# A change to a kernel

A Trainium2 kernel in raw Bass. Each change is traced through the code before it is run; then its result is given, and at the end why.

## The inputs

From the reference program:

~~~python
D_MODEL = 1024
BATCH = 1
SEQ = 256
DEPTH = 2
MEM_LEN = 256
EPS = 1e-6
Q_BLOCK = 128
A_HEADS = 8
A_QK_DIM = 64
A_V_DIM = 2 * A_QK_DIM
A_WIDTH = A_HEADS * A_V_DIM
B_WIDTH = D_MODEL // 2
CONV_W = 3
C_HEADS = 12
C_DIM = 128
C_WIDTH = C_HEADS * C_DIM
X_HEADS = 4
X_DIM = 128
X_WIDTH = X_HEADS * X_DIM
EVEN_MIX = A_WIDTH + B_WIDTH + X_WIDTH
ODD_MIX = C_WIDTH + X_WIDTH
EVEN_IN = 4 * A_WIDTH + 4 * B_WIDTH + 2 * X_WIDTH
ODD_IN = 4 * C_WIDTH + C_HEADS + 2 * X_WIDTH
DEPTH_2 = 1
GRID_W = 64
CTX_LEN = 256
HEAD_DIM = 64
ATTN_HEADS = 8
ATTN_KV_HEADS = 2
GQA_GROUP = ATTN_HEADS // ATTN_KV_HEADS
RET_HEADS = 8
ATTN_WIDTH = ATTN_HEADS * HEAD_DIM
KV_WIDTH = ATTN_KV_HEADS * HEAD_DIM
RET_WIDTH = RET_HEADS * HEAD_DIM
MIX_WIDTH = ATTN_WIDTH + RET_WIDTH
IN_PROJ_WIDTH = ATTN_WIDTH + 2 * KV_WIDTH + 4 * RET_WIDTH
FFN_HIDDEN = -(-8 * D_MODEL // (3 * 256)) * 256
N_MOD = 6
QBLOCK = 128
RET_CHUNK = 128
ROPE_BASE = 10000.0
ATTN_SCALE = HEAD_DIM ** -0.5
def setup_inputs(seed=0):
    out = dict(first_inputs(seed))
    for name, value in second_inputs(seed + 1).items():
        if name != "x":
            out[name + "_2"] = value
    return out
def setup_inputs(seed=0):
    import zlib
    import numpy as np
    out = dict(_drawn_inputs(seed))
    spreads = {}
    factors = {'e_norm_g': 3.112,
     'e_a_q_norm_g': 8.0,
     'e_a_k_norm_g': 8.0,
     'e_a_out_norm_g': 7.789,
     'e_b_conv_b': 8.0,
     'e_x_q_norm_g': 8.0,
     'e_x_k_norm_g': 8.0,
     'e_mem_norm_g': 8.0,
     'o_norm_g': 8.0,
     'o_c_q_norm_g': 8.0,
     'o_c_k_norm_g': 8.0,
     'o_x_q_norm_g': 8.0,
     'o_x_k_norm_g': 8.0,
     'o_mem_norm_g': 8.0,
     'g_post_mix_2': 200.0,
     'g_pre_ffn_2': 86.31,
     'g_post_ffn_2': 190.879,
     'q_norm_g_2': 64.0,
     'k_norm_g_2': 64.0,
     'ctx_2': 3.382,
     'c_ctx_2': 3.86,
     'b_mod_2': 8.0,
     'g_pre_mix_2': 8.0,
     'ret_decay_fwd_2': 8.0,
     'ret_decay_bwd_2': 8.0}
    for name, (base, spread) in spreads.items():
        noise = np.random.default_rng([zlib.crc32(name.encode()), seed]).standard_normal(out[name].shape)
        drawn = base * np.exp(spread * noise) if base else spread * noise
        out[name] = __import__('jax').numpy.asarray(drawn.astype(out[name].dtype))
    for name, factor in factors.items():
        out[name] = (out[name] * factor).astype(out[name].dtype)
    return out
~~~

## The kernel

This version passes the check below. Parts that the changes do not touch are left out, as marked.

~~~python
import math
from contextlib import ExitStack
import numpy as np
import concourse.bass as bass
from concourse import mybir
F32 = mybir.dt.float32
F32R = mybir.dt.float32r
ACT = mybir.ActivationFunctionType
ALU = mybir.AluOpType
AX = mybir.AxisListType
P = 128
D = 1024
T = 256
# ... lines 14 to 17 left out
PAIRK, PW = 4, 256
RAWK = 2
RAW_SLOTS, SPLIT_SLOTS, LEAD = 6, 4, 3
# ... lines 21 to 39 left out
    pos = np.arange(T).reshape(NT, P).T.astype(np.float32)
    parts["expo"] = np.concatenate([pos + 1, T - pos, T - 1 - pos, pos], axis=1)
    at, out = 0, []
# ... lines 43 to 59 left out
    def __init__(self, kind, panel=None, sub=None, h=None, src=None, dst=None, waits=(), xn=None, ready=None,
                 key=None, scale=None, bias=None, half=None, tile=None, gs=None, c=None, h_evac=None, gate=None,
                 gate_tile=None, tiles=None, prev_s=None, part=None, what=None, after=0, rows=0, chunk=None,
                 u=None, ctx=None, prev=None, mod_read=None, bias_done=None, which=None, mod_sb=None,
                 v_evac=None, g=None, rope_done=None, qfb=None, prev_o=None, qkT_sb=None, m_ready=None,
                 am_ready=None, ret_sb=None, gate_ready=None, first=None, sq_ready=None, both=False, summed=None, q=0):
        self.kind, self.on, self.free = kind, {}, {}
        self.panel, self.sub, self.h, self.src, self.dst, self.waits = panel, sub, h, src, dst, waits
        self.xn, self.ready, self.key, self.scale, self.bias, self.half = xn, ready, key, scale, bias, half
        self.tile, self.gs, self.c, self.h_evac, self.gate = tile, gs, c, h_evac, gate
        self.gate_tile, self.tiles, self.prev_s, self.part = gate_tile, tiles, prev_s, part
        self.what, self.after, self.rows, self.chunk, self.u, self.ctx = what, after, rows, chunk, u, ctx
# ... lines 72 to 74 left out
        self.gate_ready, self.first, self.sq_ready = gate_ready, first, sq_ready
        self.both, self.summed, self.q = both, summed, q
# ... lines 77 to 90 left out
        self.gain, self.rows, self.part, self.base, self.kT_sb = gain, rows, part, base, kT_sb
# ... lines 92 to 94 left out
class Plan:
    def __init__(self):
        self.steps = []
# ... lines 98 to 108 left out
        self.pos = 0
# ... lines 110 to 123 left out
        st = Step(kind, **kw)
# ... lines 125 to 127 left out
        st.free[bank] = self.busy.get(bank)
        self.busy[bank] = (by, st.on[by])
    def next_acc(self, st, by):
        st.acc = self.acc_uses % 2
# ... lines 132 to 160 left out
    def parts(self, pan, first, end):
        subk = PAIRK if pan.orient == "pair" else SUBK
        for k0 in range(first, end, subk):
# ... lines 164 to 169 left out
            if pan.src in self.src:
                turned, per = self.src[pan.src]
                waits.append(("rt_lo", turned - per + (k0 + nk) * per // KT))
            if pan.src == "y":
                waits.append(("y_ready", max(self.tile_ready[k] for k in range(k0, k0 + nk))))
# ... lines 175 to 221 left out
    def at(self, pos, make, rank=0):
        self.later.setdefault(max(pos, self.pos), []).append((rank, len(self.steps), make))
# ... lines 224 to 230 left out
        st = self.step("rows_norm", src=src, dst=dst, waits=waits, both=both, summed=summed)
# ... lines 232 to 239 left out
    def transposed(self, norm, key, scale, bias=None, pos=None, banks=("s0", "s1", "tp", "o")):
# ... lines 241 to 264 left out
        st = self.step("fold_stat", which=which, src=src, waits=loaded)
# ... lines 266 to 282 left out
    def transposed_by_k(self, xn, ready, key, scale, bias, pull=()):
        banks = ("s0", "s1", "tp", "o")
        self.fresh = 2
        st = self.step("rows_T0", xn=xn, ready=ready[0])
# ... lines 287 to 289 left out
        for j, b in enumerate(banks):
            turned.append(self.step("rows_T1", xn=xn, ready=ready[1], q=j))
            self.tick(turned[j], "rt_ps")
            turned[j].bank = b
        for k in range(KT):
            st = self.step("rows_Tk", key=key, scale=scale, bias=bias, q=k)
            st.on["rt_ps"] = turned[k % 4].on["rt_ps"]
            self.tick(st, "rt_hi", "rt_lo")
            st.bank = banks[k % 4]
            if bias is None:
                self.busy[st.bank] = ("rt_lo", st.on["rt_lo"])
            else:
                st.ready_cols = self.count["mcol_done"]
                self.uses(st, "scr", "rt_lo")
                self.busy[st.bank] = ("rt_hi", st.on["rt_hi"])
# ... lines 305 to 319 left out
    def turn_tile(self, t, xn, ready):
        for j, b in enumerate(("s0", "s1", "tp", "o")):
            st = self.step("rows_turn", xn=xn, ready=ready, part=t, q=j)
            if t == 0:
                st.free[b] = self.busy.get(b)
            else:
                self.tick(st, "rt_ps")
                self.turned[j] = st
            st.bank = b
    def take(self, k, key, scale, bias, both):
        st = self.step("rows_take", q=k, key=key, scale=scale, bias=bias, both=both)
        turned = self.turned[k % 4]
        st.on["rt_ps"], st.bank = turned.on["rt_ps"], turned.bank
        self.tick(st, "rt_hi", "rt_lo")
        st.ready_cols = self.count["mcol_done"]
        self.busy[st.bank] = ("rt_lo", st.on["rt_lo"])
        self.src[key] = st.on["rt_lo"], KT
    def mix_rows(self, ends, t, which, mod_sb, beside=None):
        st = Step("mix_rows", part=t, summed=ends, which=which, mod_sb=mod_sb)
        st.apart = beside is not None
# ... lines 340 to 342 left out
        else:
            self.steps.append(st)
# ... lines 345 to 349 left out
        if st.apart:
            self.step("mix_squares", first=st)
            beside[1]()
            self.steps.append(st)
        return st
    def mix_add(self, rows, halves=1):
        st = self.step("mix_add", part=rows.part, first=rows)
        st.halves = halves
        self.tick(st, *["post_done"] * halves)
        return st
    def row_stat(self, part, src, *waits):
        st = self.step("row_stat", part=part, src=src, waits=waits)
# ... lines 362 to 364 left out
    def row_scale(self, stat, dst, dve=(0,), act=(1,)):
        st = self.step("row_scale", part=stat.part, first=stat, dst=dst)
        st.dve, st.act = dve, act
# ... lines 368 to 373 left out
    def head(self, h, pos, gap=4, first_late=0):
# ... lines 375 to 377 left out
        kind = h.type
# ... lines 379 to 394 left out
        def f3(part=0):
            st = self.step("PT", h=h, part=part)
# ... lines 397 to 421 left out
        def due(at, make, rank=0):
            if pos is not None:
# ... lines 424 to 431 left out
    def grouped(self, pos, q, lat):
# ... lines 433 to 448 left out
        def transposes(x, part):
            st = x.pt[part] = self.step("g_PT", h=x, part=part)
# ... lines 451 to 463 left out
        def beside(n):
# ... lines 465 to 472 left out
            if self.put_off:
                self.steps.append(self.put_off.pop(0))
# ... lines 475 to 498 left out
    def load(self, what, after=0, rows=0, rows_lo=0):
        st = self.step("load", what=what, after=after, rows=rows)
        st.rows_lo = rows_lo
        self.tick(st, "loaded_" + what)
        return st
    def mod(self, pos, chunk, ctx=False, gap=2):
        pos = max(pos, self.pos)
        stride = 2 if ctx else 1
        def read(k):
            st = self.step("mod", chunk=chunk, u=k // RAWK, part=k % RAWK, ctx=ctx, prev=self.count.get("mod_read", 0),
                           after=self.count.get("mod_ps", 0), rows=self.count.get(f"mod_row{chunk % 2}", 0))
            self.tick(st, "mod_read")
            done.append(st.on["mod_read"])
# ... lines 512 to 522 left out
        def rows(out):
            st = self.step("mod_row", first=out)
            self.tick(st, f"mod_row{chunk % 2}")
            self.chunks.append(chunk)
# ... lines 527 to 534 left out
    def mod_turn(self, pos, which, chunks):
        def turn():
            assert set(chunks) <= set(self.chunks)
            st = self.step("mod_turn", which=which, rows=[(f"mod_row{i}", 16 * self.count[f"mod_row{i}"]) for i in range(2)])
            self.tick(st, "turn_ps", "mcol_done")
            self.uses(st, "tp", "mcol_done")
            self.at(self.pos + 1, lambda: self.step("mod_cols", which=which, first=st), -2)
        self.at(max(pos, self.pos), turn, 2)
    def gate_row(self, pos, chunk):
        def rows():
# ... lines 545 to 548 left out
            self.chunks.append(chunk)
# ... lines 550 to 555 left out
def make_plan(stop=None):
    pl = Plan()
    def heads(kind, g, evs, base, n, tile0, gap=4, first_late=0, **kw):
# ... lines 559 to 564 left out
    for k in range(KT):
        if k % 2 == 0:
            pl.step("pull")
        pl.tick(pl.step("x_part", scale=ROW["e_norm"], q=k), "rt_hi", "rt_lo")
    pl.src["x"] = pl.count["rt_lo"], KT
    pl.fresh = 4
# ... lines 571 to 598 left out
    ch = pl.panel(W, 4096, CW, "x", "conv_h", "col")
    pl.memory_parts(ROW["o_mem"], [b - 8, b - 7, b - 4, b - 3])(lambda: pl.load("x", rows_lo=pl.count["rt_lo"]))
    pl.panel(W, 4608, CW, "x", "conv_c", "col", h_evac=ch.on["conv_ev"])
    for k in range(3):
        pl.at(pl.pos + k, lambda k=k: pl.step("conv_taps", q=k), 1)
    pl.panel(W, 5120, CW, "x", "conv_b", "col")
    b_evac = pl.count["conv_ev"]
    pl.at(pl.pos + 1, lambda: pl.step("conv_mul", v_evac=b_evac), 1)
    ev = pl.panel(W, 5632, CW, "x", "conv_z", "col", tile=8)
    def conv_out():
        st = pl.step("conv", gate=ev.on["gate_ready"])
# ... lines 610 to 616 stand in the diff
    if stop == 1:
        pl.flush()
        pl.step("store")
        return finish(pl)
    st = pl.norm_rows("h", "gates", both=True, summed=outs)
    evs = [pl.panel("o_w_mem_kv", 0, CW, "side", "norm", gs=128, dst=("g1", 1))]
    pl.transposed(st, "x", ROW["o_norm"])
    evs.append(pl.panel("o_w_mem_kv", CW, CW, "side", "copy", dst=("g1", 2)))
    pl.tile_ready = {}
    W = "o_w_in"
    pl.panel(W, 6144, 12, "x", "forget", "row")
    def forget_turn():
        st = pl.step("forget_turn")
# ... lines 630 to 634 left out
        st = pl.step("forget_sum")
# ... lines 636 to 639 left out
    evs.append(pl.panel(W, 6156, CW, "x", "norm", gs=128, dst=("g1", 0)))
# ... lines 641 to 646 left out
        st = pl.norm_rows("g2", "g2", ("loaded_ctx", 16))
        pl.transposed(st, "side", "ctx_A", "ctx_B", pos=[pl.pos + n for n in (3, 4, 6, 7)], banks=("s0", "o", "s0", "s1"))
    for g in range(3):
# ... lines 650 to 656 left out
        evs.append(pl.panel(W, 1536 + CW * g, CW, "x", "norm", gs=128, dst=(buf, 1)))
        evs.append(pl.panel(W, 3072 + CW * g, CW, "x", "copy", dst=(buf, 2)))
# ... lines 659 to 668 left out
    pl.load("post_mix", after=pl.count["o_ps"], rows=pl.count["rt_ps"])
# ... lines 670 to 686 left out
    st = pl.norm_rows("h", "gates", both=True, summed=[o.panel.ev for o in outs])
# ... lines 688 to 693 left out
    pl.tile_ready = {}
    q = pl.panel(V, 0, CW, "x", "normrope")
    pl.panel(V, 1792, CW, "side", "copy", dst=("g2", 1))
    v_evac = pl.count["v_evac"]
    def ctx_state():
        st = pl.step("ctx_state", v_evac=v_evac)
        pl.tick(st, "state_ps", "state_sb")
        pl.uses(st, "o", "state_sb")
    pl.at(pl.pos + 2, ctx_state)
    side_done = len(pl.subs)
    def decay(n):
        if n >= 2:
            pl.tick(pl.step("ret_two", h=n - 2), "m_ready")
        if n < 8:
# ... lines 708 to 715 stand in the diff
        st = pl.step("gqa_kT", ready=[("rope_done", lat.on["rope_done"])])
        pl.tick(st, "kT_ps", "kT_sb", "g_kT")
        pl.uses(st, "tp", "kT_sb")
    pl.at(pl.pos + 1, gqa_kT)
    pl.grouped(pl.pos + 2, q, lat)
    rq = [pl.panel(V, 768, CW, "x", "rope", dst=("g1", 0), put_off=True),
          pl.panel(V, 1280, CW, "x", "rope", dst=("g1", 1), put_off=True)]
    ret_out = retention(pl, rq, pl.pos + 4)
    rq.append(pl.panel(V, 1792, CW, "x", "copy", dst=("g1", 2)))
    assert not pl.put_off and not pl.amid
    pl.panel(V, 2304, CW, "x", "gate", "col", tile=4, heads_first=True)
# ... lines 727 to 737 left out
    pl.tile_ready = {}
    pl.group_last(3)
    rows, add, stat, scaled = {}, {}, {}, {}
# ... lines 741 to 746 left out
    add[0] = pl.mix_add(rows[0], halves=2)
# ... lines 748 to 752 left out
    add[1] = pl.mix_add(rows[1], halves=2)
# ... lines 754 to 758 left out
    pl.fresh = 2
# ... lines 760 to 767 left out
    for j in range(0, FFN, PW):
        slot = j // PW % 4 * 2
        a = pl.panel("w_ffn_in", j, PW, "x", "ffa", "pair", tile=slot)
        pl.panel("w_ffn_in", FFN + j, PW, "x", "ffb", "pair", gate_tile=slot, gate=a.on["gate_ready"],
                 tiles=list(range(j // P, (j + PW) // P)))
    outs = []
    for c in range(2):
        outs.append(pl.panel("w_ffn_out", c * CW, CW, "y", ("mix", "end")[c], kts=FFN // P, c=c, which=1, mod_sb=4))
# ... lines 776 to 780 left out
def retention(pl, rq, pos):
    turned, queries, scores, out = {}, {}, {}, {}
    def ret_q():
        st = pl.step("ret_q", rope_done=pl.count["rope_done"])
        pl.tick(st, "qfb_ready")
        queries["ready"] = st.on["qfb_ready"]
    def turn(n):
# ... lines 788 to 790 left out
    def beside(n):
        if 0 < n < 4:
            turn(n)
# ... lines 794 to 809 left out
        st = pl.step("ret_back", h=n, first=out[n])
# ... lines 811 to 813 left out
        st = pl.step("ret_norm", half=half, ret_sb=pl.count["ret_sb"])
        pl.tick(st, "ret_mid", "sq_ready", "ms_ready", "rstd_ready", "rn_ready")
        pl.uses(st, "scr", "sq_ready")
    def ret_out(half):
        st = pl.step("ret_out", half=half, gate_ready=pl.gated[4])
        st.on["rn_ready"] = half + 1
        pl.tick(st, "rt_ps", "ytmp_ready", "yhi_ready", "y_ready")
# ... lines 821 to 825 left out
    pl.at(pos - 1, lambda: turn(0), 3)
# ... lines 827 to 833 left out
PASSABLE = ("sub", "split", "load_mem", "load_mem_t", "fold_stat", "mem_part", "gate_scale", "setup", "row_out", "row_in", "setup_gains", "rows_T", "evac_norm", "evac_copy", "evac_gate", "evac_conv_h", "evac_conv_c", "evac_conv_b",
            "evac_conv_z", "qkT", "scores", "PT", "pv", "oT", "forget_rows", "mod", "mod_out", "mod_take", "mod_row", "mod_turn", "gate_rows", "gate_spread", "gate_add", "load", "g_q", "gqa_kT", "g_scores", "g_exps", "g_norm", "g_PT", "g_pv", "ret_arg", "ret_exp", "ret_two", "kfb", "forget_turn", "rope_tables", "mod_cols", "conv_taps", "conv_mul", "conv", "evac_ffa", "evac_ffb")
def late_halves(steps):
    out, held = [], []
    for st in steps:
        if st.kind == "split":
            out.append(st)
            held = [(n - 1, kind, x) for n, kind, x in held]
        rest = []
        for n, kind, x in held:
            needed = st.kind not in PASSABLE and not (st.kind == "rows_norm" and not st.both) \
                or (st.kind in ("PT", "oT") and x.h and x.h is st.h)
            if n == 0 or needed:
                out.append(Step(kind, first=x))
            else:
                rest.append((n, kind, x))
        held = rest
        if st.kind != "split":
            out.append(st)
        if st.kind == "evac_norm" or (st.kind == "rows_norm" and not st.both):
            held.append((1 if st.kind == "evac_norm" and st.panel.w == "o_w_mem_kv" else 2, "late_half", st))
        elif st.kind == "scores":
            held += [(1, "late_exp", st), (1, "late_half", st)]
        elif st.kind == "evac_ffa":
            held += [(1, "late_half", st), (2, "late_two", st)]
        elif st.kind == "evac_ffb":
            held += [(1, "late_half", st), (2, "late_two", st), (3, "late_three", st)]
        elif st.kind == "evac_normrope":
            held += [(1, "late_half", st), (2, "late_two", st), (3, "late_three", st)]
        elif st.kind == "conv" or (st.kind == "evac_rope" and not st.panel.put_off) \
                or (st.kind == "pv" and st.h.type == "A"):
            held.append((1, "late_half", st))
    return out + [Step(kind, first=x) for _, kind, x in held]
def finish(pl):
    out = []
    n = len(pl.subs)
    made = 0
    def split():
        nonlocal made
# ... lines 873 to 885 stand in the diff
        out.append(st)
    out = late_halves(out)
    raws = []
    for st in out:
        if st.kind == "split":
            sub = st.sub
            if sub.k0 % RAWK == 0:
                nk = max(sub.nk, min(RAWK, sub.panel.kts - sub.k0))
                raws.append(Load(len(raws), sub.panel.w, sub.k0 * P, nk, sub.panel.col, sub.panel.ncols, None))
                sub.panel.load = raws[-1]
# ... lines 896 to 898 left out
        elif st.kind == "mod":
            if st.part == 0:
                mod_load = Load(len(raws), "w_mod", st.u * RAWK * P, RAWK, st.chunk * CW, CW, None)
                raws.append(mod_load)
            st.raw = mod_load
            st.raw.read = ("mod_read", st.on["mod_read"])
    pl.steps, pl.raws = out, raws
# ... lines 906 to 908 left out
sq_ready ms_ready rstd_ready rows_ready rows_act rt_ps rt_hi rt_lo qk_evac v_evac tanh_ready gate_ready
# ... lines 910 to 914 left out
post_done t0_done mcol_done gains_ready lam_in lam_exp tanh_c lg_exp dec_arg dec_exp setup_pool gate_ps gate_sb logf_a
taps_done dve_chain act_chain pool_chain stored""".split()
def program(nc, w, out, stop=None):
    first_c, ret_c, rope_c = constants()
    pl = make_plan(stop)
    ctx = ExitStack()
    with ctx:
        place = [(nc.sbuf_base + 31) // 32 * 32]
        def sb(name, shape, dtype=F32, at=None):
            off = place[0] if at is None else at
            t = nc.alloc_sbuf_tensor_at(name, shape, dtype, offset=off)
            if at is None:
# ... lines 927 to 952 left out
        scr = sb("scr", [P, 1024])
# ... lines 954 to 989 left out
        def grp(name, part):
            return groups[name][:, part * 1024:(part + 1) * 1024]
        def const(name, a=0, b=None):
            at, n = CONST[name]
            return cst[:, at + a:at + (n if b is None else b)]
# ... lines 995 to 1012 left out
        ropes = {n: g2[:, 2048 + 256 * i:2304 + 256 * i].rearrange("p (c t d) -> p c t d", c=2, t=NT)
                 for i, n in enumerate(("ret", "q", "k"))}
# ... lines 1015 to 1027 left out
        spsum = ctx.enter_context(nc.psum_tensor("spsum", [P, 2, CW], F32))
        tp = ctx.enter_context(nc.psum_tensor("tp", [P, CW], F32))
        opsum = ctx.enter_context(nc.psum_tensor("opsum", [P, CW], F32))
        S = {n: ctx.enter_context(nc.semaphore(n)) for n in SEMS}
# ... lines 1032 to 1035 left out
        def bank_of(name):
            b = {"s0": spsum[:, 0, :], "s1": spsum[:, 1, :], "tp": tp[:, :], "o": opsum[:, :]}[name]
            return b.rearrange("p (k t) -> p k t", t=T)
# ... lines 1039 to 1044 left out
        def slab(buf, slot, k0, nk, n):
            if nk == PAIRK:
                return buf[:, slot, :, :].rearrange("p k n -> p (k n)").rearrange("p (k n) -> p k n", n=PW)
            return buf[:, slot, k0:k0 + nk, 0:n]
# ... lines 1049 to 1053 left out
        def scale_cols(key):
            if isinstance(key, int):
                return cols[:, key:key + 8]
            return {"mix_A": mcol["mix_A"][:, :], "ctx_A": mcol["ctx_A"][:, :], "ffn_A": mcol["ffn_A"][:, :],
                    "mix_B": modc[:, 0, 0:8], "ctx_B": modc[:, 1, 0:8], "ffn_B": modc[:, 0, 24:32]}[key]
# ... lines 1059 to 1092 left out
        def _(pe):
            mm, tr = nc.tensor.matmul, nc.tensor.transpose
            def wait(pair):
                if pair:
                    pe.wait_ge(S[pair[0]], pair[1])
            def tok_tile(s, t, ks=range(SUBK)):
                pan, slot = s.panel, s.i % SPLIT_SLOTS
                o = acc[:, 2 * pan.acc + t, 0:pan.ncols]
                for k in ks:
                    hi, lo = operand(pan.src, s.k0 + k)
                    a, z = s.first and k == 0, s.last and k == s.nk - 1
                    hi, lo = hi[:, t * P:(t + 1) * P], lo[:, t * P:(t + 1) * P]
                    mm(o, hi, whi[:, slot, k, 0:pan.ncols], start=a, stop=False)
                    mm(o, hi, wlo[:, slot, k, 0:pan.ncols], start=False, stop=False)
                    last = mm(o, lo, whi[:, slot, k, 0:pan.ncols], start=False, stop=z)
                return last
            def col_tile(s, c, k):
                pan, slot = s.panel, s.i % SPLIT_SLOTS
                o = acct(pan.acc)[:, c, :]
                hi, lo = operand(pan.src, s.k0 + k)
                a, z = s.first and k == 0 and c % 2 == 0, s.last and k == s.nk - 1
                wh, wl = (t[:, slot, k, c * P:(c + 1) * P] for t in (whi, wlo))
                mm(o, wh, hi, start=a, stop=False, skip_group_check=True)
                mm(o, wl, hi, start=False, stop=False, skip_group_check=True)
                return mm(o, wh, lo, start=False, stop=z, skip_group_check=True)
            def sub(st):
# ... lines 1119 to 1125 left out
                slot = s.i % SPLIT_SLOTS
# ... lines 1127 to 1141 left out
                elif pan.orient == "tok" and s.by_k:
# ... lines 1143 to 1146 left out
                elif pan.orient == "tok":
                    for t in range(NT):
                        last = tok_tile(s, t)
                elif pan.orient == "row":
                    for k in range(s.nk):
                        hi, lo = operand(pan.src, s.k0 + k)
                        o, a, z = acc[0:pan.ncols, 2 * pan.acc, 0:T], s.first and k == 0, s.last and k == s.nk - 1
                        wh, wl = (x[:, slot, k, 0:pan.ncols] for x in (whi, wlo))
                        mm(o, wh, hi, start=a, stop=False)
                        mm(o, wl, hi, start=False, stop=False)
                        last = mm(o, wh, lo, start=False, stop=z)
                elif pan.orient == "pair":
                    for k in range(s.nk):
                        wait(s.by_k[k] if s.by_k else None)
                        kk, a, z = s.k0 + k, s.first and k == 0, s.last and k == s.nk - 1
                        for c in range(PW // P):
                            o = acc[:, 2 * pan.acc + c, :]
                            wh, wl = (slab(x, slot, 0, PAIRK, PW)[:, k, c * P:(c + 1) * P] for x in (whi, wlo))
# ... lines 1165 to 1173 left out
            def rows_T(st):
# ... lines 1175 to 1177 left out
                bank = bank_of(st.bank)
# ... lines 1179 to 1183 left out
                last.then_inc(S["rt_ps"], 1)
# ... lines 1185 to 1193 left out
            def rows_T0(st):
                for b in ("s0", "s1", "tp", "o"):
                    wait(st.free[b])
                for k in range(KT):
                    if k % 4 == 0:
                        wait(st.ready[k // 4])
                    tr(bank_of(("s0", "s1", "tp", "o")[k % 4])[:, k // 4, 0:P], rows_of[st.xn][:, 0, k * P:(k + 1) * P], ident)
            def rows_turn(st):
                wait(st.free.get(st.bank))
                ts = slice(st.part * P, (st.part + 1) * P)
# ... lines 1204 to 1207 left out
                if st.part == 1:
                    last.then_inc(S["rt_ps"], 1)
            def rows_T1(st):
# ... lines 1211 to 1214 left out
                last.then_inc(S["rt_ps"], 1)
# ... lines 1216 to 1243 left out
            def PT(st):
# ... lines 1245 to 1251 left out
                for i, b in enumerate(blocks):
                    last = tr(tp[:, i * P:(i + 1) * P], b, ident)
                last.then_inc(S["PT_ps"], 1)
            def pv(st):
# ... lines 1256 to 1265 left out
                elif h.type == "C":
# ... lines 1267 to 1347 left out
            def g_PT(st):
                x = st.h
                pe.wait_ge(S["g_p"], x.norm.on[("g_p0", "g_p")[st.part]])
                wait(st.free["tp"])
                for k in range(4):
                    last = tr(tp[:, k * P:(k + 1) * P], gp[x.n % 2][:, st.part, k * P:(k + 1) * P], ident)
# ... lines 1354 to 1366 left out
            def gqa_kT(st):
# ... lines 1368 to 1370 left out
                for i, k in enumerate((ctx_k[:, 0, :], ctx_k[:, 1, :], lat_k[:, 0, :], lat_k[:, 1, :])):
# ... lines 1372 to 1418 left out
            def ret_out(st):
# ... lines 1420 to 1425 left out
                last.then_inc(S["rt_ps"], 1)
            does = {"sub": sub, "setup": setup, "rows_T": rows_T, "rows_T0": rows_T0, "warm": warm, "warm_first": warm_first, "rows_T1": rows_T1, "rows_turn": rows_turn, "qkT": qkT_, "scores": scores, "PT": PT, "pv": pv,
                    "oT": oT, "mod_out": mod_out, "mod_turn": mod_turn, "gate_rows": gate_rows, "forget_turn": forget_turn, "forget_sum": forget_sum, "ctx_state": ctx_state,
                    "gqa_kT": gqa_kT, "g_q": g_q, "g_scores": g_scores, "g_PT": g_PT, "g_pv": g_pv,
                    "ret_T": ret_T, "ret_T2": ret_T2, "ret_scores": ret_scores, "ret_pv": ret_pv, "ret_back": ret_back,
                    "ret_out": ret_out}
            for st in pl.steps:
# ... lines 1433 to 1435 left out
        def _(act):
# ... lines 1437 to 1441 left out
            def wait(pair):
                if pair and pair[1] > 0:
                    act.wait_ge(S[pair[0]], pair[1])
            def link(ins):
                chain[0] += 1
                ins.then_inc(S["act_chain"], 1)
                act.wait_ge(S["act_chain"], chain[0])
            def raises(ins, st, name):
                ins.then_inc(S[name], 1)
# ... lines 1451 to 1469 left out
            def rows_norm(st):
                if st.summed is None:
                    before_squares(st)
                    for t in range(NT):
# ... lines 1474 to 1476 left out
                        ins = f(scr[:, :], rows_of[st.src][:, t, :], ACT.Square, accum_out=stat(st, 0)[:, t:t + 1])
                        if t == 0:
                            link(ins)
                    ins.then_inc(S["sq_ready"], 1)
# ... lines 1481 to 1485 left out
            def rows_T(st):
                hi = (xhi if st.key == "x" else shi)[:, 2 * st.q:2 * st.q + 2, :]
                wait(("rt_ps", st.on["rt_ps"]))
                a = scale_cols(st.scale)
                if st.bias is None:
                    for k in range(2):
                        kk = 2 * st.q + k
                        last = f(hi[:, k, :], bank_of(st.bank)[:, k, :], ACT.Copy, scale=a[:, kk:kk + 1])
                    last.then_inc(S["rt_hi"], 1)
                    return
                wait(("mcol_done", st.ready_cols))
                b = scale_cols(st.bias)
                tmp = scr[:, st.q % 2 * CW:st.q % 2 * CW + CW].rearrange("p (k t) -> p k t", t=T)
                for dst in (hi, tmp):
                    if dst is tmp:
                        wait(st.free["scr"] if st.q == 0 else ("rt_lo", st.on["rt_lo"] - 2))
                    for k in range(2):
                        kk = 2 * st.q + k
                        last = f(dst[:, k, :], bank_of(st.bank)[:, k, :], ACT.Identity, scale=a[:, kk:kk + 1],
                                 bias=b[:, kk:kk + 1])
                last.then_inc(S["rt_hi"], 1)
            def fold_stat(st):
                before_squares(st)
                for t in range(NT):
                    act.wait_ge(S[st.waits[t % len(st.waits)]], 16)
                    ins = f(scr[:, :], rows_of[st.src][:, t, :], ACT.Square, accum_out=stat(st, 0)[:, t:t + 1])
                    if t == 0:
                        link(ins)
                ins.then_inc(S["sq_ready"], 1)
            def x_part(st):
# ... lines 1516 to 1518 left out
                f(xhi[:, k, :], x_t[:, k, :], ACT.Copy, scale=scale_cols(st.scale)[:, k:k + 1]).then_inc(S["rt_hi"], 1)
            def mem_part(st):
                a = scale_cols(st.scale)
# ... lines 1522 to 1524 left out
                last.then_inc(S["rt_hi"], 1)
            def rows_Tk(st):
                k = st.q
                hi = (xhi if st.key == "x" else shi)[:, k, :]
                a, x = scale_cols(st.scale)[:, k:k + 1], bank_of(st.bank)[:, k // 4, :]
                wait(("rt_ps", st.on["rt_ps"]))
                if st.bias is None:
                    if k >= 4:
                        wait(("rt_lo", st.on["rt_lo"] - 4))
                    f(hi, x, ACT.Copy, scale=a).then_inc(S["rt_hi"], 1)
# ... lines 1535 to 1544 stand in the diff
                k = st.q
                a, b = (scale_cols(x)[:, k:k + 1] for x in (st.scale, st.bias))
                x = bank_of(st.bank)[:, k // 4, :]
                wait(("rt_ps", st.on["rt_ps"]))
                wait(("mcol_done", st.ready_cols))
                if k >= 4:
                    wait(("rt_lo", st.on["rt_lo"] - 4))
                ins = f(xhi[:, k, :], x, ACT.Identity, scale=a, bias=b)
                if st.both:
                    ins = f(shifted[:, k, :], x, ACT.Identity, scale=a, bias=b)
                ins.then_inc(S["rt_hi"], 1)
# ... lines 1556 to 1560 left out
            def squares(st):
                for i, x in enumerate(st.summed):
                    if st.apart and i == 0:
                        wait(("v_evac", st.on["v_evac"] - 1))
                    if st.part == 0:
# ... lines 1566 to 1570 left out
                    f(scr[:, x.c * CW:(x.c + 1) * CW], acc2(x.acc)[:, st.part, :], ACT.Square,
                      accum_out=mixsq[:, x.c, st.part:st.part + 1]).then_inc(S["sq_ready"], 1)
            def row_stat(st):
                wait(st.free["scr"])
                n = len(st.waits)
                for i, pair in enumerate(st.waits):
                    wait(pair)
                    c = slice(i * D // n, (i + 1) * D // n)
                    f(scr[:, c], rows_of[st.src][:, st.part, c], ACT.Square, accum_out=stat(st, 0)[:, i:i + 1])\
                        .then_inc(S["sq_ready"], 1)
            def row_scale(st):
                for c in st.act:
                    wait(("rstd_ready", st.first.on["rstd_ready"]))
                    src, dst = (rows_of[x][:, st.part, c * CW:(c + 1) * CW] for x in (st.first.src, st.dst))
# ... lines 1585 to 1629 left out
            def forget_log(st):
                wait(("logf_a", 1))
                link(f(fe[:, :, :], fe[:, :, :], ACT.Exp))
                f(fe[:, :, :], fe[:, :, :], ACT.Ln, bias=1.0).then_inc(S["logf_e"], 1)
# ... lines 1634 to 1643 left out
            def late_exp(st):
# ... lines 1645 to 1647 left out
                if h.type in "AC":
                    for half in range(2 if h.type == "A" else 1):
                        for t in range(NT):
# ... lines 1651 to 1653 left out
                            last = f(p, p, ACT.Exp, bias=nmx[:, i:i + 1], accum_out=rsum[:, i:i + 1])
                else:
                    wait(("PT_ps", st.prev_pt))
                    for t in range(NT):
                        last = f(pbuf[:, t * T:(t + 1) * T], spsum[:, h.n % 2, t * T:(t + 1) * T], ACT.Exp, bias=nmx[:, t:t + 1], accum_out=rsum[:, t:t + 1])
# ... lines 1659 to 1664 left out
            def pv(st):
                h = st.h
                if h.type == "A":
                    wait(("on_ready", st.on["on_ready"] - 1))
                    wait(("o_ps", st.on["o_ps"]))
                    for t in range(NT):
                        at = slice(t * P, (t + 1) * P)
                        ins = f(pv_sq[:, at], opsum[:, at], ACT.Square, accum_out=stat(st, 0)[:, t:t + 1])
                    ins.then_inc(S["sq_ready"], 1)
# ... lines 1674 to 1679 left out
            def decays(st):
                link(f(lg[:, :], lg[:, :], ACT.Exp))
# ... lines 1682 to 1700 left out
            def g_exps(st):
# ... lines 1702 to 1704 left out
                for a in range(2):
                    last = f(gp[x.n % 2][:, a, :], spsum[:, a, :], ACT.Exp, bias=nmx[:, a:a + 1],
                             accum_out=rsum[:, a:a + 1])
                last.then_inc(S["g_exp"], 1)
            def g_PT(st):
                wait(("gPT_ps", st.on["gPT_ps"]))
                wait(("go_ps", st.prev_o))
                nc.scalar.copy(gpT[:, 4 * st.part:4 * st.part + 4, :], tp[:, :].rearrange("p (k t) -> p k t", t=P))\
# ... lines 1713 to 1791 left out
            does = {"setup_gains": setup_gains, "split": split, "rows_norm": rows_norm, "rows_T": rows_T, "rows_Tk": rows_Tk,
# ... lines 1793 to 1795 left out
                    "late_exp": late_exp, "g_q": g_q, "g_exps": g_exps, "g_PT": g_PT, "g_pv": g_pv, "PT": PT, "pv": pv, "oT": oT, "decays": decays, "ctx_state": ctx_state,
# ... lines 1797 to 1799 left out
            for st in pl.steps:
# ... lines 1801 to 1803 left out
        def _(dve):
            tt, ts, stt = nc.vector.tensor_tensor, nc.vector.tensor_scalar, nc.vector.scalar_tensor_tensor
            chain = [0]
            def wait(pair):
                if pair and pair[1] > 0:
                    dve.wait_ge(S[pair[0]], pair[1])
            def link(ins):
                chain[0] += 1
                ins.then_inc(S["dve_chain"], 1)
                dve.wait_ge(S["dve_chain"], chain[0])
            def stat(st, i):
                return pv_stat[:, i, :] if st.kind == "pv" else small[:, 3 * (st.on["rstd_ready"] % 3) + i, :]
            def mean(st, n, size):
                ts(stat(st, 1)[:, 0:n], stat(st, 0)[:, 0:n], 1.0 / size, EPS, ALU.mult, ALU.add)\
# ... lines 1818 to 1823 left out
            def setup(st):
                wait(("rstd_ready", pl.fold_rstd["x"]))
                ts(x_half, x_rstd, 0.5, None, ALU.mult).then_inc(S["half_ready"], 1)
            def warm_first(st):
                nc.vector.memset(pbuf[:, 0:3 * P], 0.0).then_inc(S["warm_in"], 1)
            def x_part(st):
                k = st.q
                wait(("rt_hi", st.on["rt_hi"]))
                stt(xlo[:, k, :], x_t[:, k, :], scale_cols(st.scale)[:, k:k + 1], xhi[:, k, :].bitcast(F32), ALU.mult,
# ... lines 1833 to 1845 left out
            def setup_gains(st):
# ... lines 1847 to 1849 left out
                link(tt(prod, lam[:, :, 0, :], lam[:, :, 1, :], ALU.mult))
# ... lines 1851 to 1857 left out
                ts(gain["aon"][:, :], col2("aon"), 0.5 * (1 - LAM_INIT), None, ALU.mult)
# ... lines 1859 to 1861 left out
                link(stt(scol[:, :], scol[:, :], 1.0, cols[:, ROW["c"]:ROW["c"] + 16], ALU.add, ALU.mult))
                ts(scol[:, :], scol[:, :], 0.5, None, ALU.mult).then_inc(S["gains_ready"], 1)
                dve.wait_ge(S["gains_ready"], 1)
            def split(st):
                s, n = st.sub, st.sub.panel.ncols
                dve.wait_ge(S["hi_ready"], s.i + 1)
                slot = s.i % SPLIT_SLOTS
                tt(slab(wlo, slot, 0, s.nk, n), slab(raw, s.raw.i % RAW_SLOTS, s.koff, s.nk, n),
                   slab(whi, slot, 0, s.nk, n).bitcast(F32), ALU.subtract).then_inc(S["lo_ready"], 1)
# ... lines 1871 to 1877 left out
            def rows_norm(st):
# ... lines 1879 to 1887 left out
                for c in (slice(0, CW), slice(CW, D)):
                    ts(dst[:, 0, c], src[:, 0, c], stat(st, 2)[:, 0:1], None, ALU.mult).then_inc(S["rows_ready"], 1)
# ... lines 1890 to 1895 left out
            def rows_T(st):
                k0 = 2 * st.q
                hi, lo = (t[:, k0:k0 + 2, :] for t in ((xhi, xlo) if st.key == "x" else (shi, slo)))
                a = scale_cols(st.scale)
                if st.bias is None:
                    wait(("rt_hi", st.on["rt_hi"]))
# ... lines 1902 to 1907 left out
                wait(("rt_hi", st.on["rt_hi"]))
                tt(lo, tmp, hi.bitcast(F32), ALU.subtract).then_inc(S["rt_lo"], 1)
# ... lines 1910 to 1913 left out
            def mem_part(st):
                a = scale_cols(st.scale)
                wait(("rt_hi", st.on["rt_hi"]))
# ... lines 1917 to 1996 left out
            def scores(st):
# ... lines 1998 to 2011 left out
                if h.type == "C":
# ... lines 2013 to 2019 left out
                    for t, part in enumerate(prob_parts(h)):
                        last = nc.vector.tensor_reduce(nmx[:, t:t + 1], part, AX.X, ALU.max, negate=True)
# ... lines 2022 to 2027 left out
            def scores_late(st):
                wait(("exp_ready", st.on["exp_ready"]))
                if st.h.type == "A":
                    p = pbuf[:, :].rearrange("p (a k) -> p a k", a=2)
                    link(nc.vector.reciprocal(rinv[:, :], rsum[:, :]))
                    link(ts(rinv[:, 2:4], rinv[:, 2:4], neglam, None, ALU.mult))
                    link(ts(p[:, 1, 0:P], p[:, 1, 0:P], rinv[:, 2:3], None, ALU.mult))
                    link(ts(p[:, 1, P:384], p[:, 1, P:384], rinv[:, 3:4], None, ALU.mult))
# ... lines 2036 to 2039 left out
                link(nc.vector.reciprocal(rinv[:, 0:2], rsum[:, 0:2]))
                for t, part in enumerate(prob_parts(st.h)):
                    last = ts(part, part, rinv[:, t:t + 1], None, ALU.mult)
# ... lines 2043 to 2062 left out
            def g_norm(st):
                x = st.h
                wait(("g_exp", x.exps.on["g_exp"]))
                link(nc.vector.reciprocal(rinv[:, 0:2], rsum[:, 0:2]))
                for a in range(2):
                    p = gp[x.n % 2][:, a, :]
                    ts(p, p, rinv[:, a:a + 1], None, ALU.mult).then_inc(S["g_p"], 1)
# ... lines 2070 to 2074 left out
            def pv_late(st):
                wait(("rstd_ready", st.on["rstd_ready"]))
                wait(("gate_ready", st.gate_ready))
                link(tt(stat(st, 2)[:, 0:NT], stat(st, 2)[:, 0:NT], x_rstd, ALU.mult))
# ... lines 2079 to 2088 left out
            def mod(st):
                raw_wait(dve, st.raw)
                wait(("mod_read", st.prev))
                k = RAWK * st.u + st.part
# ... lines 2093 to 2095 left out
                src = raw[:, st.raw.i % RAW_SLOTS, st.part, :]
                for v in range(2 if st.ctx else 1):
                    c = scol[:, 8 * v + k:8 * v + k + 1]
                    m = macc[:, v if st.ctx else st.chunk % 2, :]
                    if k == 0:
                        ins = ts(m, src, c, None, ALU.mult)
                    else:
                        ins = stt(m, src, c, m, ALU.mult, ALU.add)
                ins.then_inc(S["mod_read"], 1)
            def gate_add(st):
# ... lines 2106 to 2110 left out
                link(tt(b, macc[:, c % 2, :], b, ALU.add))
                tt(g, b, g, ALU.mult).then_inc(S["gate_sb"], 1)
            def mod_cols(st):
# ... lines 2114 to 2116 left out
                for v in range(n):
                    c4 = "p (c i) -> p c i"
                    sums = tp[:, 0:16 * n].rearrange("p (c v i) -> p v c i", v=n, i=4)[:, v, :, :]
                    ins = tt(modc[:, v, a:b].rearrange(c4, i=4), sums,
                             cols[:, ROW["b_mod"] + a:ROW["b_mod"] + b].rearrange(c4, i=4), ALU.add)
                link(ins)
# ... lines 2123 to 2126 left out
                last.then_inc(S["mcol_done"], 1)
                wait(("mcol_done", st.on["mcol_done"]))
            def rope_tables(st):
                dve.wait_ge(S["loaded_rope"], 16 * 3)
                base = ropes["ret"]
                for i, n in enumerate(("q", "k")):
# ... lines 2133 to 2137 left out
                    link(tt(ropes[n][:, 1, :, 32:64], base[:, 1, :, 32:64], rep(g[:, 0:32]), ALU.mult))
            def evac_kv(st):
                ctx_side = st.kind == "evac_ctxkv"
                wait(("sq_ready", st.on["sq_ready"]))
                link(nc.vector.tensor_reduce(stat(st, 0)[:, 0:4], heads_of(scr[:, 0:256], 4, 64), AX.X, ALU.add))
# ... lines 2143 to 2159 left out
                link(tt(dst[:, :, :, 32:64], tmp[:, :, :, 0:32], rep(tb[:, 1, :, 32:64]), ALU.mult))
                link(tt(tmp, tmp, rep(tb[:, 0, :, :]), ALU.mult))
# ... lines 2162 to 2168 left out
            def rope_tile(st, t):
# ... lines 2170 to 2177 left out
                link(tt(z, x, rep(tb[:, 0, t, :]), ALU.mult))
                return tt(y, y, z, ALU.add)
            def evac_normrope(st):
                wait(("sq_ready", st.on["sq_ready"]))
                link(nc.vector.tensor_reduce(stat(st, 0)[:, 0:16], heads_of(scr[:, :], 16, 64), AX.X, ALU.add))
# ... lines 2183 to 2187 left out
            def normrope_tile(st, t):
# ... lines 2189 to 2195 left out
                link(tt(y[:, :, :, 32:64], x[:, :, :, 0:32], rep(tb[:, 1, t, 32:64]), ALU.mult))
                link(tt(x, x, rep(tb[:, 0, t, :]), ALU.mult))
                return tt(y, y, x, ALU.add)
            def decays(st):
                wait(("lg_exp", 1))
                for e in range(4):
                    for t in range(NT):
                        last = ts(dec[:, e, t, :], lg[:, 8 * (e % 2):8 * (e % 2) + 8],
# ... lines 2204 to 2218 left out
            def ret_arg(st):
# ... lines 2220 to 2223 left out
                diag = ts(ret_d[:, h, :], rett[:, 1, :], lg[:, 8 + h:9 + h], None, ALU.mult)
                for b in (0, 1):
                    ts(ret_m[:, h, b, :], rett[:, 2 + b, :], lg[:, 8 * b + h:8 * b + h + 1], None, ALU.mult)
                link(diag)
# ... lines 2228 to 2240 left out
            def ret_norm(st):
# ... lines 2242 to 2246 left out
                link(nc.vector.tensor_reduce(mu.rearrange("p (t h) -> p t h", t=NT), r, AX.X, ALU.add))
                link(ts(mu, mu, 1.0 / 64, None, ALU.mult))
                tt(r, r, each(mu), ALU.subtract).then_inc(S["ret_mid"], 1)
                wait(("sq_ready", st.on["sq_ready"]))
                link(nc.vector.tensor_reduce(mu, heads_of(scr[:, 0:512], 8, 64), AX.X, ALU.add))
                mean_rstd(st, 8, 64)
                tt(r, r, each(stat(st, 2)[:, 0:8]), ALU.mult).then_inc(S["rn_ready"], 1)
            def ret_out(st):
                wait(("rt_ps", st.on["rt_ps"]))
# ... lines 2256 to 2269 left out
            def mix_rows(st):
                t, n = st.part, len(st.summed)
                wait(("gate_sb", st.mod_sb))
                for i, x in enumerate(st.summed):
                    wait(("sq_ready", st.on["sq_ready"] - (n - 1 - i)))
                    if x.c == 0 or n == 1:
                        link(ts(stat(st, 0)[:, 0:1], mixsq[:, 0, t:t + 1], 1.0 / D, EPS, ALU.mult, ALU.add))
# ... lines 2277 to 2281 left out
            def mix_product(st, x):
                t, c = st.part, slice(x.c * CW, (x.c + 1) * CW)
# ... lines 2284 to 2289 left out
            def mix_add(st):
                t, x = st.part, st.first
# ... lines 2292 to 2297 left out
            def row_stat(st):
# ... lines 2299 to 2303 left out
                link(ts(stat(st, 1)[:, 1:2], stat(st, 0)[:, 0:1], 1.0 / D, EPS, ALU.mult, ALU.add))
# ... lines 2305 to 2307 left out
            def rows_take(st):
                k = st.q
                wait(("rt_hi", st.on["rt_hi"]))
                if not st.both:
                    a, b = (scale_cols(x)[:, k:k + 1] for x in (st.scale, st.bias))
                    link(ts(shifted[:, k, :], bank_of(st.bank)[:, k // 4, :], a, b, ALU.mult, ALU.add))
                tt(xlo[:, k, :], shifted[:, k, :], xhi[:, k, :].bitcast(F32), ALU.subtract).then_inc(S["rt_lo"], 1)
            def row_scale(st):
                for c in st.dve:
                    wait(("rstd_ready", st.first.on["rstd_ready"]))
                    src, dst = (rows_of[x][:, st.part, c * CW:(c + 1) * CW] for x in (st.first.src, st.dst))
# ... lines 2319 to 2324 stand in the diff
                        hi[:, st.q, :].bitcast(F32), ALU.mult, ALU.subtract).then_inc(S["rt_lo"], 1)
                    return
                tt(lo[:, st.q, :], scr[:, st.q % 4 * T:st.q % 4 * T + T], hi[:, st.q, :].bitcast(F32), ALU.subtract)\
                    .then_inc(S["rt_lo"], 1)
            def half_of(st):
                at = CW if st.kind == "evac_ffa" else 0
                return scr[:, at:at + CW].rearrange("p (c t) -> p c t", t=T)
            def ffa_sum(st):
                wait(("ff_lo", st.on["ff_lo"]))
                tt(gates[:, st.tile:st.tile + 2, :], acc2(st.acc)[:, :, 0:T], half_of(st), ALU.add).then_inc(S["ff_sum"], 1)
            def ffb_sum(st):
# ... lines 2336 to 2371 left out
            for st in pl.steps:
# ... lines 2373 to 2375 left out
        def _(pool):
            def wait(pair):
                if pair and pair[1] > 0:
                    pool.wait_ge(S[pair[0]], pair[1])
# ... lines 2380 to 2392 left out
            def forget_rows(st):
                wait(("s_rd", st.prev))
                wait(("cum_out", 16))
                wait(("mcol_done", 1))
# ... lines 2397 to 2430 left out
            def load(st):
                wait(("o_ps", st.after))
                wait(("rt_ps", st.rows))
# ... lines 2434 to 2437 left out
                elif st.what == "ctx":
                    pool.dma_start(rows_of["g2"], w["ctx_2"].rearrange("b (t p) d -> p (b t) d", p=P)).then_inc(s, 16)
                elif st.what == "rope":
# ... lines 2441 to 2443 left out
                elif st.what == "ret":
# ... lines 2445 to 2455 left out
            for st in pl.steps:
# ... lines 2457 to 2495 left out
    named.update(const_first=first_c, const_ret=ret_c, const_rope=rope_c)
# ... lines 2497 to 2505 left out
~~~

## The check

Each version is built for the chip and then run in the instruction-level simulator with its race detector on. The run must end, and the outputs must be finite and agree with the reference within bounds. A version can fail by a data race, a semaphore race, a deadlock, NaN or inf, wrong values, a read of memory that it has not written, or a refusal by the build. The simulator fills memory that was never written with NaN and refuses most reads of bytes that still belong to an earlier tile. The race detector takes semaphore waits and drains, with what follows from them, as order. Queue order serves between TensorE's matmuls and transposes, except in the row-tile case below; on another engine it does not order a compute instruction's write after an earlier compute instruction's read, whatever the distance. It also counts as data races, when nothing orders them, two engines on one PSUM bank and 32-partition quadrant, reads included; two matmuls from different row tiles of one tiling mode into one bank and quadrant; and two Pool instructions in which different Q7 cores both read or both write the same 16 partitions, the cores being counted from each operand's start partition. A wait on an engine's compute instruction covers its earlier compute instructions. Most reads of SBUF or PSUM bytes last written under another tensor's name are refused, padding included.

## Change 1, to the kernel above

~~~diff
--- before.py
+++ after.py
@@ -610,7 +610,7 @@
         pl.tick(st, "ytmp_ready", "yhi_ready", "y_ready")
         for k in range(8, 12):
             pl.tile_ready[k] = st.on["y_ready"]
-    pl.at(pl.pos + 2, conv_out, 1)
+    pl.at(pl.pos + 1, conv_out, 1)
     outs = [pl.panel("e_w_out", c * CW, CW, "y", "resid", kts=EVEN_Y // P, c=c, order=[(0, 8), (12, 16), (8, 12)])
             for c in range(2)]
     assert not any(pl.pending.values())
@@ -708,8 +708,8 @@
             pl.tick(pl.step("ret_arg", h=n, after=side_done), "m_arg")
         if 1 <= n < 9:
             pl.tick(pl.step("ret_exp", h=n - 1), "m_exp")
-    for n in range(10):
-        pl.at(pl.pos + (1 if n < 5 else 4) + n, lambda n=n: decay(n), 1)
+    for n, slot in enumerate((1, 1, 2, 2, 4, 9, 10, 11, 12, 13)):
+        pl.at(pl.pos + slot, lambda n=n: decay(n), 1)
     pl.queries(pl.pos + 3, q)
     lat = pl.panel(V, 512, 256, "x", "latkv")
     def gqa_kT():
@@ -873,13 +873,22 @@
         if made < n:
             out.append(Step("split", sub=pl.subs[made]))
             made += 1
-    for st in pl.steps:
+    moved = []
+    for at, st in enumerate(pl.steps):
         if st.kind == "sub":
             upto = st.sub.i + LEAD - (st.sub.pair not in (None, "first") or st.tile == 0)
             if st.sub.hold is not None:
                 upto = min(upto, st.sub.hold)
+            turn = pl.steps[at + 1] if at + 1 < len(pl.steps) else None
+            if st.tile is None and turn is not None and turn.kind == "g_PT" and turn.part == 1:
+                out += [st, turn]
+                moved.append(turn)
             while made <= upto and made < n:
                 split()
+            if out[-1] is turn or turn in moved:
+                continue
+        if st in moved:
+            continue
         if st.kind == "pull":
             split()
             continue
@@ -1535,10 +1544,11 @@
                     return
                 b = scale_cols(st.bias)[:, k:k + 1]
                 wait(("mcol_done", st.ready_cols))
-                f(hi, x, ACT.Identity, scale=a, bias=b)
+                ins = f(hi, x, ACT.Identity, scale=a, bias=b)
                 if k == 0:
-                    wait(st.free["scr"])
-                elif k >= 4:
+                    ins.then_inc(S["rt_hi"], 1)
+                    return
+                if k >= 4:
                     wait(("rt_lo", st.on["rt_lo"] - 4))
                 f(scr[:, k % 4 * T:k % 4 * T + T], x, ACT.Identity, scale=a, bias=b).then_inc(S["rt_hi"], 1)
             def rows_take(st):
@@ -2319,6 +2329,12 @@
                     ts(dst, src, stat(st.first, 2)[:, 0:1], None, ALU.mult).then_inc(S["rows_ready"], 1)
             def rows_Tk(st):
                 hi, lo = ((xhi, xlo) if st.key == "x" else (shi, slo))
+                if st.bias is not None and st.q == 0:
+                    wait(("rt_ps", st.on["rt_ps"]))
+                    wait(("mcol_done", st.ready_cols))
+                    wait(st.free["scr"])
+                    a, b = (scale_cols(x)[:, 0:1] for x in (st.scale, st.bias))
+                    link(ts(scr[:, 0:T], bank_of(st.bank)[:, 0, :], a, b, ALU.mult, ALU.add))
                 wait(("rt_hi", st.on["rt_hi"]))
                 if st.bias is None:
                     stt(lo[:, st.q, :], bank_of(st.bank)[:, st.q // 4, :], scale_cols(st.scale)[:, st.q:st.q + 1],
~~~

### Trace

1. The hunks in order.
- Hunk 1: `conv_out` is scheduled at `pl.pos + 1` instead of `pl.pos + 2`. It touches the "conv" step, `ytmp_ready`, `yhi_ready`, `y_ready` and `pl.tile_ready[8..11]`.
- Hunk 2: `decay(n)` gets the offsets (1, 1, 2, 2, 4, 9, 10, 11, 12, 13). It touches steps `ret_two`, `ret_arg`, `ret_exp`, and semaphores `m_ready`, `m_arg`, `m_exp`.
- Hunk 3: in `finish`, a "sub" step followed by `g_PT` with part 1 is emitted with that `g_PT` ahead of the `split()` calls. It touches step order, bank `tp`, `gpT` and the split slots.
- Hunk 4: ScalarE `rows_Tk`, bias case, k == 0: only `hi` is written, it increments `rt_hi`, and the `scr` write and its wait on `st.free["scr"]` leave.
- Hunk 5: VectorE `rows_Tk`, bias case, q == 0: a new `ts` reads `bank_of(st.bank)[:, 0, :]` and writes `scr[:, 0:T]`, ahead of the wait on `rt_hi`.

2. Hunks 4 and 5, the banks. In `transposed_by_k`, `banks = ("s0", "s1", "tp", "o")` and `st.bank = banks[k % 4]`, with `st.on["rt_ps"] = turned[k % 4].on["rt_ps"]`. For k = 0 the bank is "s0", which is `spsum[:, 0, :]`: 512 fp32 per partition, one 2 KiB bank. `bank_of` views it as `p k t` with t = 256, so `[:, 0, :]` is columns 0 to 255 on all 128 partitions, all four quadrants. k = 4 reads columns 256 to 511 of the same bank; k = 7 reads the upper half of "o".

3. ScalarE at k = 0 after the change. It runs `wait(("rt_ps", st.on["rt_ps"]))`, then `wait(("mcol_done", st.ready_cols))`, then `ins = f(hi, x, ACT.Identity, scale=a, bias=b)` with `x = bank_of(st.bank)[:, k // 4, :]`, a read of s0 columns 0 to 255. Then `ins.then_inc(S["rt_hi"], 1)` and `return`. The `rt_hi` count is still one per step, as `self.tick(st, "rt_hi", "rt_lo")` expects.

4. VectorE at q = 0 after the change. The waits are `rt_ps`, `mcol_done` and `st.free["scr"]`. Then `link(ts(scr[:, 0:T], bank_of(st.bank)[:, 0, :], a, b, ALU.mult, ALU.add))` reads s0 columns 0 to 255. Only after it comes `wait(("rt_hi", st.on["rt_hi"]))`.

5. Does anything order the VectorE read of s0 against the ScalarE read of s0? Each candidate is tested.
- `rt_ps` at this count is raised by TensorE in `rows_T1`, `last.then_inc(S["rt_ps"], 1)`. Both engines wait on it, and it precedes both reads.
- `mcol_done` is raised by VectorE in `mod_cols`, which ScalarE also awaits before its read. It precedes both.
- `st.free["scr"]` names the previous user of `scr`, from a plan step earlier than this one. It cannot carry the ScalarE instruction of this step.
- `link` increments `dve_chain`, and only `dve.wait_ge(S["dve_chain"], chain[0])` waits on it. ScalarE at k = 0 has no wait on any VectorE count of this step: the `rt_lo` wait is under `if k >= 4`.
- `rt_hi` would order ScalarE before VectorE, but its wait stands below the `ts`.
Neither read is ordered after the other. The Trainium skill, PSUM — Partial Sum Buffer, states that any two different engines on one bank and quadrant collide, a ScalarE read with a VectorE read included, and that the readers mostly get wrong data. The check counts this as a data race.

6. Contrast with the passing lines. Before the change VectorE never read PSUM in the bias case: it computed `tt(lo[:, st.q, :], scr[...], hi..., ALU.subtract)` from SBUF only. In `rows_take`, where VectorE does read the bank, `wait(("rt_hi", st.on["rt_hi"]))` stands first and `link(ts(shifted[:, k, :], bank_of(st.bank)...` second. Hunk 5 has the two in the reverse order.

7. Is the path reached? `transposed_by_k` plans `rows_Tk` with `bias=bias` and has a bias branch, and `scale_cols` offers "mix_B" and "ffn_B". The calls to `transposed_by_k` are in lines left out. The printed passing code carries a full bias branch for `rows_Tk` on both engines, and hunks 4 and 5 act on that branch alone, so any call with a bias meets step 5 at its first trip.

8. The rest of the `rows_Tk` loop. Let the counts of the loop start at r. At k = 1, 2, 3 ScalarE reads s1, tp and o and writes `scr` columns 256 to 511, 512 to 767 and 768 to 1023; VectorE does not touch those banks. At k = 4 ScalarE's first `f(hi, x, ...)` reads s0 before `wait(("rt_lo", st.on["rt_lo"] - 4))`, that is before `rt_lo` = r + 1. That read too is unordered with the VectorE `ts` of q = 0: a second instance on the same bank. The second `f` at k = 4 overwrites `scr[:, 0:256]` after `rt_lo` = r + 1, which follows the `tt` of q = 0, so that overwrite is closed. At k = 7 the wait is r + 4, covering q = 3.

9. The wait that left ScalarE. `wait(st.free["scr"])` at k = 0 used to guard the ScalarE writes at k = 1 to 3 into `scr[:, 256:1024]`. It now runs on VectorE only, and ScalarE waits on no VectorE count until k = 4. If the previous reader of those columns is not already covered by `rt_ps` or `mcol_done`, that is a further write-after-read race. The earlier user is set in lines left out, so this one is possible only.

10. Legality of the new `ts`. One PSUM tensor input, an fp32 SBUF output, two fp32 `[128, 1]` pointer scalars; the same operand form is valid for VectorE, which reads PSUM in any dtype. `scr[:, 0:T]` is written under its own name before the `tt` reads it, and `link` orders the two. No buffer is added.

11. Hunk 3, duplicates. When the condition holds, `out += [st, turn]`, the splits follow, and `turn in moved` is true, so `continue` skips the append of `st`. On the next trip `if st in moved: continue` drops `turn`. When the condition fails, `turn` is not yet in `out`, so `out[-1] is turn` is false. For a last step `turn` is None and is not in `moved`. Each step is emitted once. Does the sub now precede its own split? `upto` reaches `i + 3` or `i + 2`, so earlier subs have normally made split i; a `hold` could narrow that, and its values are left out. `g_PT` keeps its waits on `g_p`, `st.free["tp"]`, `gPT_ps` and `go_ps`.

12. Hunk 2. Old offsets were 1, 2, 3, 4, 5, 9, 10, 11, 12, 13. New ones are 1, 1, 2, 2, 4 and then the same. The sequence is still non-decreasing. Equal positions share rank 1 and `len(self.steps)`, so their order depends on the sort in lines left out. The bodies of `ret_exp` and `ret_two` are not printed, so their waits cannot be traced.

13. Hunk 1. `conv_out` still passes `gate=ev.on["gate_ready"]`, and consumers wait through `waits.append(("y_ready", max(self.tile_ready[k] ...)))`. Tiles 8 to 11 come last in `order`, and an earlier `conv_out` sets `tile_ready` sooner, which keeps the lookup valid. `conv_mul` was queued at `pl.pos + 1` as counted before the `conv_z` panel, and `conv_out` at `pl.pos + 1` after it, so it stays ahead of "conv".

14. Weighing. The unordered ScalarE and VectorE reads of bank s0 at k = 0 follow from printed lines and hold on every schedule once the bias branch runs; they rank first. The k = 4 read is the same fault again. The lost `scr` wait of step 9 is a possible race of the same class. A deadlock from hunks 2 or 3 is not shown by any printed line. The forecast is a data race, a PSUM bank conflict on `spsum[:, 0, :]`.

Verdict before the run: it fails with a data race (chance of passing: 6 in 100).

### Result

The version failed with a data race.

~~~text
PsumBankConflict: PSUM bank conflict (core 0): DVE READ(spsum) and the earlier Activation READ(spsum) both use PSUM bank 4, partitions 0-31, and nothing orders them: the earlier instruction is Activation instruction #501 and engine DVE is only synchronized with Activation instructions through #499.
Prior Instruction I-8024 : ACT Activation wait:S[mcol_done]>=2 out=[dt.float32r@xx_52_set:[[4096, 128], [1, 256]]] in=[dt.float32@spsum_set:[[1024, 128], [1, 256]], dt.float32@modc_87_set:[[96, 128], [1, 1]], dt.float32@mc_mix_A_88_set:[[8, 128], [1, 1]], 0] func=ActivationFunctionType.Identity  update:S[rt_hi]++1
Current Instruction I-10242 : DVE TensorScalarPtr wait:S[sq_ready]>=34 out=[dt.float32@scr_70_set:[[1024, 128], [1, 256]]] in=[dt.float32@spsum_set:[[1024, 128], [1, 256]], dt.float32@mc_mix_A_88_set:[[8, 128], [1, 1]], dt.float32@modc_87_set:[[96, 128], [1, 1]]] op0=AluOpType.mult reverse0=False op1=AluOpType.add reverse1=False apply_transpose=False is_tensor_scalar_addr=False is_scalar_tensor_tensor=False is_tensor_tensor_scan=False negate_second_output=False  update:S[dve_chain]++1
~~~

## Trying a fix

Step 5 found this: Activation #501, the k == 0 read of `spsum`, against the DVE `ts`, synchronized only through #499. Step 8's k == 4 read needs ordering too, and step 9's lost wait needs restoring. The repair supplies `rt_hi` before `ts`, and `rt_lo` before k == 4.

~~~diff
--- before.py
+++ after.py
@@ -1545,10 +1545,11 @@
                 b = scale_cols(st.bias)[:, k:k + 1]
                 wait(("mcol_done", st.ready_cols))
+                if k >= 4:
+                    wait(("rt_lo", st.on["rt_lo"] - 4))
                 ins = f(hi, x, ACT.Identity, scale=a, bias=b)
                 if k == 0:
                     ins.then_inc(S["rt_hi"], 1)
+                    wait(st.free["scr"])
                     return
-                if k >= 4:
-                    wait(("rt_lo", st.on["rt_lo"] - 4))
                 f(scr[:, k % 4 * T:k % 4 * T + T], x, ACT.Identity, scale=a, bias=b).then_inc(S["rt_hi"], 1)
             def rows_take(st):
@@ -2330,4 +2331,5 @@
             def rows_Tk(st):
                 hi, lo = ((xhi, xlo) if st.key == "x" else (shi, slo))
+                wait(("rt_hi", st.on["rt_hi"]))
                 if st.bias is not None and st.q == 0:
                     wait(("rt_ps", st.on["rt_ps"]))
@@ -2336,5 +2338,4 @@
                     a, b = (scale_cols(x)[:, 0:1] for x in (st.scale, st.bias))
                     link(ts(scr[:, 0:T], bank_of(st.bank)[:, 0, :], a, b, ALU.mult, ALU.add))
-                wait(("rt_hi", st.on["rt_hi"]))
                 if st.bias is None:
                     stt(lo[:, st.q, :], bank_of(st.bank)[:, st.q // 4, :], scale_cols(st.scale)[:, st.q:st.q + 1],
~~~

The `rt_hi` wait puts the k == 0 ScalarE read before `ts`; `rt_lo` puts `ts` before the k == 4 read, and the bank's release through `rt_hi` then covers `ts` as well. All counts stay, and each wait needs only an increment planned earlier, so no cycle arises here. The main risk is a fault in the reordered decay or `g_PT` steps, which come later and rest partly on left-out lines. Chance of passing: 85 in 100.

The patched version passed the check.

The run confirms the patched whole, though not on a chip. The patch cures the fault. It gives up the overlap of the two "s0" reads at k == 0, while VectorE keeps the `scr` write. At k = 5 to 7 the `rt_lo` wait above the `hi` read is more order than needed; only k == 4 shares a bank with `ts`. No run tested the k == 4 order or the restored `scr` wait alone. The try says that the lost `scr` wait needs restoring, but that need is not shown: no run tested it alone.

## Why change 1 failed

The rule is that two engines on one PSUM bank and 32-partition quadrant must be ordered, reads included. The check states it, and the Trainium skill, PSUM — Partial Sum Buffer, states it for the chip: overlapping accesses raise `PSUM_COLLISION`, status 1004, and the readers mostly get wrong data. Before the change the bias case of VectorE's `rows_Tk` read only `scr` and `hi`, after `rt_hi`, so ScalarE alone read the bank there.

The trace in hindsight. Step 5 decided it, naming the pair that the message reports.

Step 9 has one false clause: "ScalarE waits on no VectorE count until k = 4". It waits on `mcol_done`, raised by VectorE in `mod_cols`, at every k.

Step 7 rested on left-out calls; the operands `mc_mix_A` and `modc` show that the bias branch runs. Steps 9, 11, 12 and 13 also rested on left-out lines. The patched version keeps the `conv_out`, `decay` and `g_PT` changes, which settles steps 11 to 13 for the simulator only. The message names only the pair at k = 0.

To carry over. When a PSUM read is moved to a second engine to run beside the first, check that the new read and each read by the first engine of that bank and quadrant are ordered by a wait, in either direction. A shared wait on the TensorE producer does not order the two readers.
